# A change to a kernel

A Trainium2 kernel in raw Bass. Each change is traced through the code before it is run; then its result is given, and at the end why.

## The inputs

From the reference program:

~~~python
D_MODEL = 1024
BATCH = 1
SEQ = 512
DEPTH = 2
HEAD_DIM = 64
N_Q_HEADS = 8
N_KV_HEADS = 2
GQA_GROUP = N_Q_HEADS // N_KV_HEADS
WINDOW = 128
ROPE_THETA = 10000.0
RET_HEADS = 4
RET_QK_DIM = 128
RET_V_DIM = 2 * RET_QK_DIM
RET_CHUNK = 128
RET_THETA = 10000.0
D_FF = 4 * D_MODEL
EPS = 1e-6
ATT_Q = N_Q_HEADS * HEAD_DIM
ATT_KV = N_KV_HEADS * HEAD_DIM
RET_QK = RET_HEADS * RET_QK_DIM
RET_V = RET_HEADS * RET_V_DIM
SPLIT_SIZES = (ATT_Q, ATT_KV, ATT_KV, RET_QK, RET_QK, RET_V, RET_V, D_MODEL, D_MODEL)
W_IN = sum(SPLIT_SIZES)
SPLIT_POINTS = tuple(int(v) for v in np.cumsum(SPLIT_SIZES)[:-1])
GRID_W = 64
CTX_LEN = 256
D_MIX = D_MODEL
D_MLSTM = D_MIX // 2
D_NA = D_MIX - D_MLSTM
H_MLSTM = D_MLSTM // HEAD_DIM
H_NA = D_NA // HEAD_DIM
N_GATE = 4 * H_MLSTM
D_IN = 4 * D_MLSTM + 3 * D_NA + N_GATE
MLSTM_CHUNK = 64
NA_ROWS_MAX = 8
NA_COLS = 16
D_FF_2 = 4 * D_MODEL
N_MOD = 6
ROPE_BASE = 10000.0
F_BIAS_LO = 3.0
F_BIAS_HI = 6.0
_drawn_inputs = setup_inputs
def setup_inputs(seed=0):
    out = dict(first_inputs(seed))
    for name, value in second_inputs(seed + 1).items():
        if name != "x":
            out[name + "_2"] = value
    return out
def setup_inputs(seed=0):
    import zlib
    import numpy as np
    out = dict(_drawn_inputs(seed))
    spreads = {}
    factors = {'sinks': 6.938,
     'norm1_g_2': 5.777,
     'mlstm_norm_g_2': 8.0,
     'rpb_2': 8.0,
     'norm2_g_2': 4.381,
     'final_g_2': 2.844}
    for name, (base, spread) in spreads.items():
        noise = np.random.default_rng([zlib.crc32(name.encode()), seed]).standard_normal(out[name].shape)
        drawn = base * np.exp(spread * noise) if base else spread * noise
        out[name] = jnp.asarray(drawn.astype(out[name].dtype))
    for name, factor in factors.items():
        out[name] = (out[name] * factor).astype(out[name].dtype)
    return out
~~~

## The kernel

This version passes the check below. Parts that the changes do not touch are left out, as marked.

~~~python
P = 128
D_MODEL, SEQ, DEPTH = 1024, 512, 2
KT = D_MODEL // P
HALF_KT = KT // 2
TT = SEQ // P
D_FF = 4 * D_MODEL
QUARTERS = D_FF // D_MODEL
EPS = 1e-6
HEAD = 64
WINDOW = 128
ATT_HEADS, ATT_GROUPS = 8, 2
ATT_Q, ATT_KV = 512, 128
RET_HEADS, RET_QK, RET_V = 4, 128, 256
CTX = 256
ALL = CTX + SEQ
# ... lines 16 to 21 left out
RING, RAW = 4, 2
# ... lines 23 to 26 left out
SEVENS = (0,)
BLOCK_FF, HALF_BLOCKS = 4, D_FF // 512 - 2
# ... lines 29 to 75 left out
    at = np.cumsum([0, ATT_Q, ATT_KV, ATT_KV, RET_HEADS * RET_QK, RET_HEADS * RET_QK,
                    RET_HEADS * RET_V, RET_HEADS * RET_V, D_MODEL])
# ... lines 78 to 105 left out
        first = {"q": 0, "k": 512, "v": 1024, "o": 1536, "nq": 2048, "nk": 2560, "nv": 3072}
# ... lines 107 to 149 left out
def hybrid_then_dit(nc, dram, out):
# ... lines 151 to 153 left out
    F, R = mybir.dt.float32, mybir.dt.float32r
# ... lines 155 to 158 left out
    def sb(name, at, shape, dt=F):
# ... lines 160 to 187 left out
    DYN = 135 * KB
# ... lines 189 to 292 left out
    t_hi = sb("t_hi", DYN, [2, 7, ALL // 2], R)
    t_lo = sb("t_lo", DYN + 21 * KB, [2, 7, ALL // 2], R)
    t_sum = sb("t_sum", DYN + 42 * KB, [3, ALL // 2])
    hid = sb("hid", DYN + 54 * KB, [2 * ALL])
# ... lines 297 to 308 left out
    with ctx:
# ... lines 310 to 318 left out
        hi_ready, lo_ready, chunk_used = sem("hi_ready"), sem("lo_ready"), sem("chunk_used")
        bank_read = [sem(f"bank_read{j}") for j in range(RING)]
# ... lines 321 to 339 left out
        v2_ready, uhi_ready, ulo_ready = sem("v2_ready"), sem("uhi_ready"), sem("ulo_ready")
# ... lines 341 to 352 left out
        token_sums, tokens_hi, tokens_lo = sem("token_sums"), sem("tokens_hi"), sem("tokens_lo")
        seventh_ready, seventh_read = sem("seventh_ready"), sem("seventh_read")
# ... lines 355 to 374 left out
        X, C = slice(CTX, ALL), slice(0, CTX)
        FIRST_MOD = 2 * DEPTH
# ... lines 377 to 385 left out
        RB_X, RB_C = 5, 6
# ... lines 387 to 414 left out
        def sevens_before(L):
            return sum(l in SEVENS for l in range(L))
        def tiles_before(L):
            return DEPTH * N_MLP + sum(KT if l in SEVENS else N_MLP for l in range(L))
        def squares_before(L):
            return (DEPTH + L) * N_MLP
        def wide_half(need_ctx):
            return (ALL if need_ctx else SEQ) // 2
        def pair_of(L, b, m):
            return b * BLOCK_FF + (sevens_before(L) * HALF_BLOCKS * BLOCK_FF + m)
        def sums_of(L, b, e):
# ... lines 426 to 432 stand in the diff
            return [(hp, c, t) for hp in range(H2 // 2) for c, n in ((0, TT), (1, CT if need_ctx else 0)) for t in range(n)]
        def x_units(u, units):
            return sum(1 for hp, c, t in units[:u] if not c)
        def place(u, need_ctx):
            return (2 if need_ctx else 3) * u + 1
        def tiles_after(u, units, need_ctx, late, late_last):
            end = [4 * c + 3 + (late if c + 1 < N_TILES else late_last) for c in range(N_TILES)]
# ... lines 440 to 489 left out
        def _(pool):
            def lower(g, j):
                pool.wait_ge(hi_ready, g * RING + (j + 1))
                for a in range(0, KT * P, LOWER):
                    c = slice(a, a + LOWER)
                    last = nc.gpsimd.tensor_tensor(w_lo[:, j, c], w_raw[:, j % RAW, c], w_hi[:, j, c].bitcast(F), ALU.subtract)
# ... lines 496 to 594 left out
        def _(pe):
# ... lines 596 to 603 left out
            def arrive(g, j, more=0):
                pe.wait_ge(lo_ready, g * RING + (j + 1 + more))
                pe.wait_ge(bank_read[j], g + 2)
            def first_chunk(g, j, n):
# ... lines 608 to 614 left out
                last.then_inc(chunk_used, 1)
# ... lines 616 to 622 left out
            def chunk(g, j, rhs_hi, rhs_lo, pads=0):
                arrive(g, j, pads)
                product(g, j, ps[:, j, :], rhs_hi, rhs_lo).then_inc(chunk_used, 1 + pads)
# ... lines 626 to 650 left out
            with pe.Fori(0, DEPTH) as l:
# ... lines 652 to 697 left out
                half(0, 1).then_inc(chunk_used, 1)
                pe.wait_ge(v_done, l + 1)
                for u in range(N_ATT):
# ... lines 701 to 718 left out
                    if c < N_ATT:
                        half(j, 1).then_inc(chunk_used, 1)
# ... lines 721 to 771 left out
                half(0, 1).then_inc(chunk_used, 1)
# ... lines 773 to 782 left out
                for j in range(RING):
# ... lines 784 to 786 left out
                    product(g0 + G_WA, j, ps[:, 4 + j, :], o_hi, o_lo, range(4, 8)).then_inc(chunk_used, 1)
# ... lines 788 to 792 left out
                with pe.Fori(0, 2) as i:
                    for j in range(RING):
# ... lines 795 to 802 left out
                        last.then_inc(chunk_used, 1)
# ... lines 804 to 811 left out
                def down(q):
                    with pe.Fori(0, 2) as i:
                        for j in range(RING):
# ... lines 815 to 821 left out
                            last.then_inc(chunk_used, 1)
# ... lines 823 to 843 left out
            def sums_2(n, need_ctx):
                second = tokens_of(parts_of(need_ctx)[1])
                for one in range(2):
# ... lines 847 to 850 left out
                    for t in second:
                        last = nc.tensor.matmul(ps[:, 7, t:t + 1], squares_2[one * (KT - 1)][:, t * P:(t + 1) * P], ones[:, 0:1],
                                                start=(one == 0 and t == second[0]), stop=(one == 1), skip_group_check=True)
                last.then_inc(sq_used, 1)
            def spread_2(n, need_ctx):
                second = tokens_of(parts_of(need_ctx)[1])
                pe.wait_ge(diag_ready, n + 1)
                nc.tensor.matmul(ps[:, AHEAD_2[n - FIRST_MOD - 1], 0:len(second) * P], ones, diag_2[:, second[0]:ST, :].rearrange("p t q -> p (t q)"),
# ... lines 859 to 899 left out
            def normed(g, j, need_ctx):
                arrive(g, j)
                for k in range(KT):
                    last = blocks_2(j, k, c_hi[:, k, :], c_lo[:, k, :], need_ctx)
                last.then_inc(chunk_used, 1)
            def first_normed(g, need_ctx, n):
                first, second = parts_of(need_ctx)
                def first_block(j, k):
                    if k == 0:
                        arrive(g, j)
                    block_2(ps[:, 4 + j, 0:CTX] if need_ctx else ps[:, j, 0:CTX], j, k, c_hi[:, k, :], c_lo[:, k, :], first)
                ahead_ramp(n, need_ctx, [(j, k) for j in range(RING - 1) for k in range(KT)], first_block)
                for k in range(KT):
                    pe.wait_ge(hlo_ready, tiles_at(n, second) + k + 1)
                    for j in range(RING - 1):
                        last = block_2(ps[:, j, :] if need_ctx else ps[:, j, CTX:SEQ], j, k, c_hi[:, k, :], c_lo[:, k, :], second)
                        if k == KT - 1:
                            last.then_inc(chunk_used, 1)
                normed(g, RING - 1, need_ctx)
            def hidden_chunk(g, j, done, need_ctx):
                arrive(g, j)
                for k in range(KT):
                    pe.wait_ge(ulo_ready, done + (k + 1))
                    last = blocks_2(j, k, u2_hi[:, k, :], u2_lo[:, k, :], need_ctx)
                last.then_inc(chunk_used, 1)
            def hidden_down(g, q, L, need_ctx):
# ... lines 926 to 936 stand in the diff
                    nc.tensor.matmul(ps[:, bank, 0:wide], hi[:, w], t_l, start=False, stop=False, skip_group_check=True)
# ... lines 938 to 977 stand in the diff
                    up_after_sevens(L, b, g + b * 2, need_ctx)
                    down_by_sevens(L, b, g + b * 2, need_ctx)
                up_after_sevens(L, HALF_BLOCKS, g + 2 * HALF_BLOCKS, need_ctx)
                for j in range(RING):
                    normed(g + 2 * HALF_BLOCKS + 1, j, need_ctx)
            def hidden_last(g, L, n, need_ctx):
                first, second = parts_of(need_ctx)
                done = tiles_before(L) + (0 if L in SEVENS else (QUARTERS - 1) * KT)
                for j in range(RING):
                    hidden_chunk(g, j, done, need_ctx)
                for j in range(RING - 2):
                    hidden_chunk(g + 1, j, done, need_ctx)
                for j in range(RING - 2, RING):
                    arrive(g + 1, j)
# ... lines 992 to 994 left out
                for j in range(RING - 2, RING):
                    for k in range(KT):
                        last = block_2(ps[:, j, 0:second.stop - second.start], j, k, u2_hi[:, k, :], u2_lo[:, k, :], second)
# ... lines 998 to 1003 left out
                    last.then_inc(chunk_used, 1)
# ... lines 1005 to 1010 left out
            def attention(L, need_ctx, first, g0):
                def blocks(p):
                    return 2 * KT if has_ctx(p, need_ctx) and (L, p) != (1, 2) else KT
                def parts(p, a):
                    g, j, end = g0 + p // RING, p % RING, blocks(p)
                    if a >= end:
                        return
                    if a == 0:
                        pe.wait_ge(lo_ready, g * RING + j + 1)
                        if p >= 2:
                            pe.wait_ge(bank_read[(p - 2) % RING], g0 + (p - 2) // RING + 3)
                    if a == KT and p >= 1:
                        pe.wait_ge(bank_read[(p - 1) % RING], g0 + (p - 1) // RING + 3)
                    for i in range(a, a + 4):
                        last = one_block(p, i)
                    if a + 4 == end:
                        last.then_inc(chunk_used, 1)
# ... lines 1028 to 1034 left out
                def finish(p):
                    if p in BY_TOKEN:
                        src = zm[:, Z_TILES.index(p) % 2, :] if STREAM_2[p][0] == "v" else zn[:, :]
                        to_tokens(src, L * len(BY_TOKEN) + BY_TOKEN.index(p), p % 2, 2)
                def roped(*tiles):
                    pe.wait_ge(rope_2, L * len(ROTATED) + max(ROTATED.index(AT[one]) for one in tiles) + 1)
# ... lines 1041 to 1057 left out
                for k in range(KT):
                    pe.wait_ge(hlo_ready, tiles_at(FIRST_MOD + 2 * L, X) + k + 1)
                    for p in range(2):
                        last = one_block(p, k)
                        if k == KT - 1:
                            last.then_inc(chunk_used, 1)
                for p in range(2, FILLS[0][0]):
                    for q in range(blocks(p) // 4):
                        parts(p, 4 * q)
# ... lines 1067 to 1074 left out
                for v in range(SLOTS):
# ... lines 1076 to 1078 left out
                    second = max(1, n // 2 - 1)
                    third = min(n - 1, second + max(1, n // 4))
# ... lines 1081 to 1104 left out
            def neighborhood(L, need_ctx, g0, parts, finish):
# ... lines 1106 to 1194 left out
                for i, u in enumerate(rest):
                    if u + 1 < len(units):
                        scores(u + 1)
                    if i:
                        share = early[(i - 1) * len(early) // (len(rest) - 1):i * len(early) // (len(rest) - 1)]
                        for c, k, part in share:
# ... lines 1201 to 1205 left out
                            if (c, k, part) == early[0]:
                                last.then_inc(chunk_used, 3)
# ... lines 1208 to 1221 left out
                for c in range(2):
                    for part in both:
                        last = out_block(c, KT - 1, part)
                    last.then_inc(chunk_used, 1)
                for c in range(2, KT - 2):
# ... lines 1227 to 1236 left out
                    last.then_inc(chunk_used, 1)
# ... lines 1238 to 1244 left out
                for c in range(KT - 2, KT):
# ... lines 1246 to 1254 left out
                    last.then_inc(chunk_used, 1)
# ... lines 1256 to 1297 left out
            def mlstm_results(L, v, first):
# ... lines 1299 to 1304 left out
                fresh = [True, True]
# ... lines 1306 to 1363 left out
        def _(act):
# ... lines 1365 to 1574 left out
            def ahead_tail(n, need_ctx, L, col, done):
                first, second = parts_of(need_ctx)
# ... lines 1577 to 1618 left out
            def normed(n, second, L, col):
                for k in range(KT):
                    act.wait_ge(hf_ready, tiles_at(n, X) - FIRST_H * KT + (k + 1))
                    at = L * ADA + col + k
                    nc.scalar.activation(c_hi[:, k, second], hf_2[:, k % 2, second], ACT.Identity, bias=mod[:, 0, at:at + 1]).then_inc(hhi_ready, 1)
# ... lines 1624 to 1651 left out
            def gate_columns(L):
# ... lines 1653 to 1656 left out
                nc.scalar.activation(wkey_t[:, :, :, :], weight[:, :, 0:2, 0:H2], ACT.Copy).then_inc(key_copied, 1)
            def attention(L, need_ctx, first, g0):
                heads = (ST - first) * 2
                def take(p, then_split=True):
# ... lines 1661 to 1663 left out
                    act.wait_ge(chunk_used, g * RING + (j + 1))
                    if kind in ("q", "k", "v", "nv"):
                        z = Z_TILES.index(p)
                        if z >= 2:
                            before = Z_TILES[z - 2]
                            if before in ROTATED:
                                act.wait_ge(rope_2, L * len(ROTATED) + ROTATED.index(before) + 1)
                            else:
                                act.wait_ge(bank_read[before % RING], g0 + before // RING + 3)
                    if kind in ("q", "k"):
                        if has_ctx(p, need_ctx):
                            nc.scalar.activation((qm if kind == "q" else km)[:, hp, C], c_bank, ACT.Copy)
                        nc.scalar.activation(zm[:, z % 2, X], x_bank, ACT.Copy).then_inc(bank_read[j], 1)
                    elif kind == "v":
                        nc.scalar.activation(zm[:, z % 2, C], c_bank, ACT.Copy)
                        nc.scalar.activation(zm[:, z % 2, X], x_bank, ACT.Copy).then_inc(z_ready, 1)
                    elif kind == "nv":
# ... lines 1681 to 1684 left out
                        nc.scalar.activation(zn[:, X].rearrange("p (c r) -> p c r", r=GRID_ROWS),
                                             x_bank.rearrange("p (r c) -> p c r", c=GRID_W), ACT.Copy).then_inc(z_ready, 1)
# ... lines 1687 to 1690 left out
                    elif kind in ("nq", "nk"):
# ... lines 1692 to 1699 left out
                        nc.scalar.activation(one, bank, ACT.Copy).then_inc(bank_read[j], 1)
# ... lines 1701 to 1717 left out
                def keys_by_token(hp):
# ... lines 1719 to 1721 left out
                    nc.scalar.activation(k_tok[:, :, :].rearrange("p t d -> p (t d)"), ps[:, 3:5, :].rearrange("p b t -> p (b t)")[:, 0:ALL],
                                         ACT.Copy, scale=HEAD ** -0.5).then_inc(ktok_copied, 1)
                def squares_of(hp):
                    act.wait_ge(ln_p, (L * PAIRS + hp) * 2 + 1)
                    nc.scalar.activation(hq[:, first:ST, :, :], hs[:, hp % 2, first:ST, :, :], ACT.Square).then_inc(ln_a, 1)
# ... lines 1727 to 1729 left out
                def upper(hp):
                    act.wait_ge(yu_ready, L * 4 + (hp + 1))
                    nc.scalar.activation(ym_hi[:, hp, first * P:ALL], qm[:, hp, first * P:ALL], ACT.Copy).then_inc(yhi_ready, 1)
# ... lines 1733 to 1791 left out
                def context_scores(u):
# ... lines 1793 to 1798 left out
                    nc.scalar.activation(sn[:, u % 2, :, NA_KEYS:NA_KEYS + CTX], ps[:, 3:5, NA_KEYS:NA_KEYS + CTX], ACT.Copy,
                                         scale=HEAD ** -0.5).then_inc(nsc_done, 1)
                def by_key(u):
# ... lines 1802 to 1805 left out
                    nc.scalar.activation(pn[:, :, 0:wide], ps[:, 5:7, 0:wide], ACT.Copy).then_inc(pt_copied, 1)
                def output_upper(u):
                    hp, c, t = units[u]
                    act.wait_ge(pv_ready, unit0 + (u + 1))
                    if c:
                        nc.scalar.activation(yn_hi[hp][:, C], ps[:, 7, 0:CTX], ACT.Copy).then_inc(ohi_ready, 1)
                        return
                    nc.scalar.activation(by_row(yn_hi[hp][:, X]), by_column(ps[:, 7, :]), ACT.Copy).then_inc(ohi_ready, 1)
# ... lines 1814 to 1848 left out
            for L in range(DEPTH):
# ... lines 1850 to 1855 left out
                normed(FIRST_MOD + 2 * L, X, L, 0)
# ... lines 1857 to 1861 left out
                normed(FIRST_MOD + 2 * L + 1, parts_of(need_ctx)[1], L, 3 * KT)
                lo = first * P
                def up_2(q):
                    with act.Fori(0, 2) as i:
                        g = g0 + q * 4 + i + G_UP
                        for j in range(RING):
                            act.wait_ge(chunk_used, g * RING + (j + 1))
# ... lines 1869 to 1872 left out
                            act.wait_ge(v2_ready, q * KT + i * 4 + (squares_before(L) + j + 1))
                            nc.scalar.activation(u2_hi[:, ds(i * 4 + j, 1), lo:ALL].rearrange("p o t -> p (o t)"), hf_2[:, j % 2, lo:ALL], ACT.Copy).then_inc(uhi_ready, 1)
                def split_parts(g, j, pair):
                    act.wait_ge(chunk_used, g * RING + (j + 1))
                    act.wait_ge(part_sums, pair * 4 + 4)
                    nc.scalar.activation(s_hi[j][:, :], s_raw[:, :], ACT.Copy).then_inc(parts_hi, 1)
                    nc.scalar.activation(w_hi[:, j, :], w_raw[:, j % RAW, :], ACT.Copy).then_inc(hi_ready, 1)
# ... lines 1880 to 1905 stand in the diff
                    positive(g, 0)
                    split(g, 0)
                    block_of_sevens(L, 0, g)
                    with act.Fori(1, HALF_BLOCKS) as b:
                        block_of_sevens(L, b, g + b * 2)
                    last, two, before = g + 2 * HALF_BLOCKS, 2 * wide_half(need_ctx), (QUARTERS - 1) * KT
                    for i in range(KT):
                        at, j = last + i // RING, i % RING
                        if i:
                            if i >= 2:
                                act.wait_ge(ulo_ready, tiles_before(L) + i - 1)
                            positive(at, j)
                            split(at, j)
                        act.wait_ge(v2_ready, squares_before(L) + before + i + 1)
                        nc.scalar.activation(u2_hi[:, i, lo:ALL], hid[:, i % 2 * two:(i % 2 + 1) * two], ACT.Copy).then_inc(uhi_ready, 1)
# ... lines 1921 to 1929 left out
                done = g0 + G_UP + 4 * QUARTERS - 2
                for k in range(KT - 2):
                    split(done + k // RING, k % RING)
                    square_2(k, 0 if need_ctx else CT, done)
                ahead_tail(FIRST_MOD + 2 * L + 2, need_ctx, L + 1, 0, done)
        @block.vector
        def _(dve):
# ... lines 1937 to 1948 left out
            def lower(n, k, gain):
                dve.wait_ge(hhi_ready, n * KT + (k + 1))
                nc.vector.scalar_tensor_tensor(h_lo[:, k, :], x[:, k, :], gain[:, k:k + 1], h_hi[:, k, :].bitcast(F),
                                               ALU.mult, ALU.subtract).then_inc(hlo_ready, 1)
# ... lines 1953 to 1971 left out
            with dve.Fori(0, DEPTH) as l:
# ... lines 1973 to 1985 left out
                def rope(n, g, j, cos, sin, dst):
                    dve.wait_ge(bank_read[j], g + 3)
                    if not isinstance(n, int) or n:
# ... lines 1989 to 2015 left out
                def output_lower(u):
# ... lines 2017 to 2020 left out
                    nc.vector.tensor_tensor(o_lo[at], ps[rows, 7, 0:2 * P].rearrange("p (e q) -> p e q", e=2),
                                            o_hi[at].bitcast(F), ALU.subtract).then_inc(olo_ready, 1)
# ... lines 2023 to 2102 left out
                with dve.Fori(0, 2) as i:
                    g = g0 + i + G_RG
                    def ret_lower(j):
                        dve.wait_ge(rhi_ready, l * KT + i * 4 + (j + 1))
                        one = (slice(None), ds(i * 4 + j, 1), slice(None))
                        nc.vector.tensor_tensor(r_lo[one].rearrange("p o t -> p (o t)"), tmp_2[:, j % 2, :],
                                                r_hi[one].rearrange("p o t -> p (o t)").bitcast(F), ALU.subtract).then_inc(rlo_ready, 1)
                    for j in range(RING):
                        dve.wait_ge(chunk_used, g * RING + (j + 1))
# ... lines 2112 to 2126 left out
                with dve.Fori(0, 2) as i:
                    for m in range(RING):
                        (ga, ja), (gb, jb), (gy, jy) = [(g0 + i * 3 + (G_MIX + c // RING), c % RING) for c in range(3 * m, 3 * m + 3)]
                        one = (slice(None), ds(i * 4 + m, 1), slice(None))
                        for g, j, dst in ((ga, ja, stage), (gb, jb, stage_2)):
                            dve.wait_ge(chunk_used, g * RING + (j + 1))
# ... lines 2133 to 2137 left out
                        dve.wait_ge(chunk_used, gy * RING + (jy + 1))
# ... lines 2139 to 2147 left out
                        nc.vector.tensor_tensor(mix_lo[one].rearrange("p o t -> p (o t)"), tmp_2[:, m % 2, :],
                                                mix_hi[one].rearrange("p o t -> p (o t)").bitcast(F), ALU.subtract).then_inc(mlo_ready, 1)
                    dve.wait_ge(mlo_ready, l * KT + i * 4 + RING)
                for k in range(KT):
                    j = k % RING
                    dve.wait_ge(chunk_used, (g0 + G_OUT) * RING + (k + 1))
# ... lines 2154 to 2179 left out
                def up(q, i):
                    g = g0 + q * 4 + i + G_MLP
                    last_quarter = isinstance(q, int)
                    def hidden_lower(j):
                        dve.wait_ge(uhi_ready, l * N_MLP + q * KT + i * 4 + (j + 1))
                        one = (slice(None), ds(i * 4 + j, 1), slice(None))
                        nc.vector.tensor_tensor(u_lo[one].rearrange("p o t -> p (o t)"), tmp[:, j % 2, :],
                                                u_hi[one].rearrange("p o t -> p (o t)").bitcast(F), ALU.subtract).then_inc(ulo_ready, 1)
# ... lines 2188 to 2290 left out
            def ahead_tail(n, m, need_ctx, L, gain, col, g, at, x_banks, c_banks):
                a, add = n - FIRST_MOD - 1, n - FIRST_MOD
                k6, k7 = KT - 2, KT - 1
                first, second = parts_of(need_ctx)
# ... lines 2295 to 2350 left out
            def modulated(n, m, second, L, gain, col):
                if n == FIRST_MOD:
# ... lines 2353 to 2356 left out
                    parts = ((X, x[:, :, :], 0, ps[:, RB_X, :]),)
                else:
                    second_diagonal(n, second)
                    parts = ((second, x[:, :, second.start - CTX:SEQ], 0, ps[:, AHEAD_2[n - FIRST_MOD - 1], 0:second.stop - second.start]),)
# ... lines 2361 to 2411 left out
            def gate_sums(L, between, values):
# ... lines 2413 to 2439 left out
                nc.vector.tensor_tensor(gap[fw, :, :], key[fw, :, :], ends(fw, 0, ST, P - 1), ALU.subtract).then_inc(decay_v, 1)
                nc.vector.tensor_tensor(gap[bw, :, :], key[bw, :, :], ends(bw, 0, ST, 0), ALU.subtract).then_inc(decay_v, 1)
                nc.vector.tensor_tensor(gap[fq, 1:ST, :], ends(fw, 0, ST - 1, P - 1), top[fw, 1:ST, :], ALU.subtract).then_inc(decay_v, 1)
                nc.vector.tensor_tensor(gap[bq, 2:ST - 1, :], ends(bw, 3, ST, 0), top[bw, 2:ST - 1, :], ALU.subtract).then_inc(decay_v, 1)
                nc.vector.tensor_tensor(gap[bq, 0:1, :], ends(bw, 1, 2, 0), top[bw, 0:1, :], ALU.subtract).then_inc(decay_v, 1)
# ... lines 2445 to 2447 left out
            def neighborhood(L, need_ctx, first, g0):
# ... lines 2449 to 2458 left out
                def lower(u):
                    hp, c, t = units[u]
                    dve.wait_ge(ohi_ready, DEPTH * N_ATT + L * H2 + group(u, units, need_ctx) + 1)
                    if c:
                        nc.vector.tensor_tensor(yn_lo[hp][:, C], ps[:, 7, 0:CTX], yn_hi[hp][:, C].bitcast(F), ALU.subtract).then_inc(olo_ready, 1)
                        return
                    nc.vector.tensor_tensor(by_row(yn_lo[hp][:, X]), by_column(ps[:, 7, :]), by_row(yn_hi[hp][:, X].bitcast(F)),
                                            ALU.subtract).then_inc(olo_ready, 1)
# ... lines 2467 to 2503 left out
            def mlstm(L, first, g0):
# ... lines 2505 to 2591 left out
                def lower(hp):
                    c = slice(first * P, ALL)
                    dve.wait_ge(yhi_ready, L * 4 + (hp + 1))
                    nc.vector.tensor_tensor(ym_lo[:, hp, c], qm[:, hp, c], ym_hi[:, hp, c].bitcast(F), ALU.subtract).then_inc(ylo_ready, 1)
# ... lines 2596 to 2632 left out
            def add_to_stream(g, j, k, at, need_ctx):
                dve.wait_ge(chunk_used, g * RING + (j + 1))
# ... lines 2635 to 2639 left out
            def add_last(g, k, at, m, L, need_ctx, first, x_bank, c_bank):
                if k >= 2:
                    add_square_2(m, k - 1, first)
                dve.wait_ge(chunk_used, g * RING + k + 1)
# ... lines 2644 to 2652 left out
            for L in range(DEPTH):
# ... lines 2654 to 2658 left out
                dve.wait_ge(chunk_used, g0 * RING + 1)
# ... lines 2660 to 2683 left out
                def hidden(q):
                    with dve.Fori(0, 2) as i:
                        g = g0 + q * 4 + i + G_UP
                        def hidden_lower_2(j):
                            done = q * KT + i * 4 + (tiles_before(L) + j + 1)
                            dve.wait_ge(uhi_ready, done)
                            one = (slice(None), ds(i * 4 + j, 1), slice(lo, ALL))
                            nc.vector.tensor_tensor(u2_lo[one].rearrange("p o t -> p (o t)"), hf_2[:, j % 2, lo:ALL],
                                                    u2_hi[one].rearrange("p o t -> p (o t)").bitcast(F), ALU.subtract).then_inc(ulo_ready, 1)
                        for j in range(RING):
# ... lines 2694 to 2696 left out
                            nc.vector.tensor_tensor(hf_2[:, j % 2, lo:ALL], sq_2[:, j % 2, lo:ALL], sq_2[:, j % 2, lo:ALL], ALU.mult).then_inc(v2_ready, 1)
# ... lines 2698 to 2701 left out
                wide = wide_half(need_ctx)
                def part_sums_of(g, j, pair):
                    a11, a12, a21, a22 = [w_raw[:, j % RAW, a * QUAD:(a + 1) * QUAD] for a in range(4)]
                    s3, s2, s4 = [s_raw[:, a * QUAD:(a + 1) * QUAD] for a in range(3)]
                    dve.wait_ge(raw_ready[j % RAW], g * 32 + 16 * (j // RAW + 1))
                    if not isinstance(pair, int) or pair:
                        dve.wait_ge(parts_free, pair)
                    nc.vector.tensor_tensor(s3, a11, a21, ALU.subtract).then_inc(part_sums, 1)
                    nc.vector.tensor_tensor(a21, a21, a22, ALU.add).then_inc(part_sums, 1)
                    dve.wait_ge(part_sums, pair * 4 + 1)
# ... lines 2712 to 2738 stand in the diff
                    if need_ctx:
                        nc.vector.scalar_tensor_tensor(cx[:, k, :], ps[:, bank, 0:CTX], mod[:, 1, at:at + 1], cx[:, k, :], ALU.mult, ALU.add)
                    return nc.vector.scalar_tensor_tensor(x[:, k, 0:c], ps[:, bank, wide - c:wide], mod[:, 0, at:at + 1], x[:, k, 0:c], ALU.mult, ALU.add)
                def onto_second(k, bank):
# ... lines 2743 to 2790 stand in the diff
                    mlp_by_sevens(g0 + G_UP)
                else:
                    with dve.Fori(0, QUARTERS - 1) as q:
                        hidden(q)
                        with dve.Fori(0, 2) as i:
                            for j in range(RING):
                                add_to_stream(g0 + q * 4 + i + (G_UP + 2), j, i * 4 + j, L * ADA + 5 * KT, need_ctx)
                    hidden(QUARTERS - 1)
                done = g0 + G_UP + 4 * QUARTERS - 2
                for k in range(KT - 2):
                    add_last(done, k, L * ADA + 5 * KT, 2 * L + 2, L, need_ctx, 0 if need_ctx else CT, k % RING, 4 + k % RING)
                ahead_tail(FIRST_MOD + 2 * L + 2, FIRST_H + 2 * L + 2, need_ctx, L + 1, V_N1, 0, done, L * ADA + 5 * KT, (2, 3), (6, 7))
# ... lines 2803 to 2875 left out
~~~

## The check

Each version is built for the chip and then run in the instruction-level simulator with its race detector on. The run must end, and the outputs must be finite and agree with the reference within bounds. A version can fail by a data race, a semaphore race, a deadlock, NaN or inf, wrong values, a read of memory that it has not written, or a refusal by the build. The simulator fills memory that was never written with NaN and refuses most reads of bytes that still belong to an earlier tile.

## Change 1, to the kernel above

~~~diff
--- before.py
+++ after.py
@@ -426,7 +426,11 @@
             return b * 2 + (sevens_before(L) * HALF_BLOCKS * 2 + e)
         def down_at(g, m):
             return (g + 1, m + 1) if m + 1 < RING else (g + 2, 0)
-        SEVEN_BANKS = ((1, 2, 5), (3, 7, 6))
+        SEVEN_BANKS = ((1, 2, 5), (3, 7, 6), (0, 4, 5), (3, 7, 6))
+        SEVENTHS = ((0, 1), (0, 5), (1, 1), (1, 5), (0, 2), (0, 3), (0, 6), (1, 2), (0, 7), (1, 3), (1, 6), (2, 1), (1, 7), (2, 5),
+                    (2, 6), (2, 3), (2, 7), (2, 2), (3, 1), (3, 5), (3, 6), (3, 3), (3, 7), (3, 2))
+        def sevenths(L, b, m, i):
+            return b * len(SEVENTHS) + (sevens_before(L) * HALF_BLOCKS * len(SEVENTHS) + SEVENTHS.index((m, i)) + 1)
         def has_ctx(p, need_ctx):
             return need_ctx or STREAM_2[p][0] not in ("q", "o", "nq")
         def natt_units(need_ctx):
@@ -926,11 +930,9 @@
                 with pe.Fori(0, 2) as i:
                     for j in range(RING):
                         hidden_chunk(g + i, j, q * KT + tiles_before(L), need_ctx)
-            def seventh(bank, j, main, part, quad, wide, fresh, sums):
+            def seventh(bank, j, main, part, quad, wide, fresh):
                 hi, lo = (w_hi[:, j, :], w_lo[:, j, :]) if main else (s_hi[j], s_lo[j])
                 for e in range(2):
-                    if sums:
-                        pe.wait_ge(tokens_lo, sums[e])
                     w = slice(part * QUAD + e * P, part * QUAD + (e + 1) * P)
                     t_h, t_l = t_hi[:, e, quad, 0:wide], t_lo[:, e, quad, 0:wide]
                     nc.tensor.matmul(ps[:, bank, 0:wide], hi[:, w], t_h, start=(fresh and e == 0), stop=False, skip_group_check=True)
@@ -938,40 +940,82 @@
                     last = nc.tensor.matmul(ps[:, bank, 0:wide], lo[:, w], t_h, start=False, stop=(e == 1), skip_group_check=True)
                 return last
             def down_by_sevens(L, b, g, need_ctx):
-                wide = wide_half(need_ctx)
+                wide, n = wide_half(need_ctx), sums_of(L, b, 1) * 4
+                def first(m):
+                    at, j = down_at(g, m)
+                    arrive(at, j)
+                    if m == 0:
+                        pe.wait_ge(bank_read[2], g + 3)
+                        pe.wait_ge(tokens_lo, n + 1)
+                    if m == 1:
+                        pe.wait_ge(bank_read[3], g + 3)
+                    if m == 2:
+                        pe.wait_ge(bank_read[0], g + 4)
+                    if m == 3:
+                        pe.wait_ge(bank_read[2], g + 4)
+                        pe.wait_ge(seventh_read, sevenths(L, b, 1, 3))
+                    seventh(SEVEN_BANKS[m][0], j, True, 0, 0, wide, True).then_inc(seventh_ready, 1)
+                def second(m):
+                    if m == 0:
+                        pe.wait_ge(tokens_lo, n + 3)
+                    seventh(SEVEN_BANKS[m][1], down_at(g, m)[1], True, 1, 2, wide, True).then_inc(seventh_ready, 1)
+                def third(m):
+                    pe.wait_ge(seventh_read, sevenths(L, b, m, 5))
+                    seventh(SEVEN_BANKS[m][2], down_at(g, m)[1], False, 2, 3, wide, False).then_inc(seventh_ready, 1)
+                def fourth(m):
+                    pe.wait_ge(seventh_read, sevenths(L, b, m, 7))
+                    seventh(SEVEN_BANKS[m][0], down_at(g, m)[1], True, 3, 6, wide, False).then_inc(chunk_used, 1)
+                def fifth(m):
+                    if m == 0:
+                        pe.wait_ge(tokens_lo, n + 2)
+                    if m == 2:
+                        pe.wait_ge(seventh_read, sevenths(L, b, 0, 3))
+                    seventh(SEVEN_BANKS[m][2], down_at(g, m)[1], True, 2, 4, wide, True).then_inc(seventh_ready, 1)
+                def sixth(m):
+                    pe.wait_ge(seventh_read, sevenths(L, b, m, 1))
+                    if m == 0:
+                        pe.wait_ge(tokens_lo, n + 4)
+                    seventh(SEVEN_BANKS[m][0], down_at(g, m)[1], False, 1, 5, wide, False).then_inc(seventh_ready, 1)
+                def last_one(m):
+                    pe.wait_ge(seventh_read, sevenths(L, b, m, 6))
+                    seventh(SEVEN_BANKS[m][0], down_at(g, m)[1], False, 0, 1, wide, False).then_inc(seventh_ready, 1)
                 normed(g + 1, 0, need_ctx)
-                for m in range(BLOCK_FF):
-                    at, j = down_at(g, m)
-                    done = pair_of(L, b, m) * 6
-                    sums = [sums_of(L, b, e) * 2 for e in range(2)]
-                    run, second, third = SEVEN_BANKS[m % 2]
-                    arrive(at, j)
-                    if m < 2:
-                        pe.wait_ge(bank_read[m + 2], g + 3)
-                    else:
-                        pe.wait_ge(bank_read[m - 1], g + 4)
-                        pe.wait_ge(seventh_read, pair_of(L, b, m - 1) * 6)
-                    seventh(run, j, True, 0, 0, wide, True, None if m else [n + 1 for n in sums]).then_inc(seventh_ready, 1)
-                    seventh(third, j, True, 2, 4, wide, True, None if m else [n + 2 for n in sums]).then_inc(seventh_ready, 1)
-                    pe.wait_ge(seventh_read, done + 1)
-                    seventh(run, j, False, 1, 5, wide, False, None).then_inc(seventh_ready, 1)
-                    pe.wait_ge(seventh_read, done + 2)
-                    seventh(third, j, False, 2, 3, wide, False, None).then_inc(seventh_ready, 1)
-                    pe.wait_ge(seventh_read, done + 3)
-                    seventh(run, j, False, 0, 1, wide, False, None).then_inc(seventh_ready, 1)
-                    seventh(second, j, True, 1, 2, wide, True, None).then_inc(seventh_ready, 1)
-                    pe.wait_ge(seventh_read, done + 5)
-                    seventh(run, j, True, 3, 6, wide, False, None).then_inc(chunk_used, 1)
+                first(0)
+                fifth(0)
+                first(1)
+                fifth(1)
+                second(0)
+                third(0)
+                sixth(0)
+                second(1)
+                last_one(0)
+                third(1)
+                fourth(0)
+                sixth(1)
+                first(2)
+                last_one(1)
+                fifth(2)
+                fourth(1)
+                sixth(2)
+                third(2)
+                last_one(2)
+                second(2)
+                fourth(2)
+                first(3)
+                fifth(3)
+                sixth(3)
+                third(3)
+                last_one(3)
+                second(3)
+                fourth(3)
             def up_after_sevens(L, b, g, need_ctx):
-                for j in range(1, RING):
-                    if j == 1:
-                        pe.wait_ge(bank_read[3], g + 2)
-                        pe.wait_ge(seventh_read, pair_of(L, b, -1) * 6)
-                    if j == 2:
-                        pe.wait_ge(seventh_read, pair_of(L, b, 0) * 6)
-                    if j == 3:
-                        pe.wait_ge(bank_read[0], g + 3)
-                    normed(g, j, need_ctx)
+                pe.wait_ge(seventh_read, sevenths(L, b - 1, 2, 3))
+                normed(g, 1, need_ctx)
+                pe.wait_ge(seventh_read, sevenths(L, b - 1, 3, 3))
+                normed(g, 2, need_ctx)
+                pe.wait_ge(bank_read[0], g + 3)
+                pe.wait_ge(seventh_read, sevenths(L, b - 1, 3, 2))
+                normed(g, 3, need_ctx)
             def mlp_by_sevens(L, g, need_ctx):
                 down_by_sevens(L, 0, g, need_ctx)
                 with pe.Fori(1, HALF_BLOCKS) as b:
@@ -1880,26 +1924,39 @@
                 def tokens_upper(L, b, e):
                     n, wide = sums_of(L, b, e), wide_half(need_ctx)
                     act.wait_ge(token_sums, n * 4 + 2)
-                    nc.scalar.activation(t_hi[:, e, 0:4, 0:wide], hid[:, 0:4 * wide].rearrange("p (q t) -> p q t", q=4), ACT.Copy).then_inc(tokens_hi, 1)
+                    nc.scalar.activation(t_hi[:, e, 1:4, 0:wide], hid[:, wide:4 * wide].rearrange("p (q t) -> p q t", q=3), ACT.Copy).then_inc(tokens_hi, 1)
                     act.wait_ge(token_sums, n * 4 + 4)
-                    nc.scalar.activation(t_hi[:, e, 4:7, 0:wide], t_sum[:, :, 0:wide], ACT.Copy).then_inc(tokens_hi, 1)
+                    nc.scalar.activation(t_hi[:, e, 5:7, 0:wide], t_sum[:, 1:3, 0:wide], ACT.Copy).then_inc(tokens_hi, 1)
+                def tokens_upper_first(L, b, e):
+                    n, wide = sums_of(L, b, e), wide_half(need_ctx)
+                    act.wait_ge(v2_ready, b * BLOCK_FF + (squares_before(L) + 2 * e + 1))
+                    nc.scalar.activation(t_hi[:, e, 0, 0:wide], hid[:, 0:wide], ACT.Copy).then_inc(tokens_hi, 1)
+                    act.wait_ge(token_sums, n * 4 + 1)
+                    nc.scalar.activation(t_hi[:, e, 4, 0:wide], t_sum[:, 0, 0:wide], ACT.Copy).then_inc(tokens_hi, 1)
                 def positive(g, j):
                     at = j % 2 * 2 * wide_half(need_ctx)
                     act.wait_ge(chunk_used, g * RING + (j + 1))
                     if need_ctx:
                         nc.scalar.activation(hid[:, at:at + CTX], ps[:, 4 + j, 0:CTX], ACT.Relu)
                     nc.scalar.activation(hid[:, at + ALL - SEQ - lo:at + ALL - lo], ps[:, j, :], ACT.Relu).then_inc(bank_read[j], 1)
+                    act.wait_ge(bank_read[j], g + 3)
+                    one = hid[:, at:at + 2 * wide_half(need_ctx)]
+                    nc.scalar.activation(one, one, ACT.Square).then_inc(v2_ready, 1)
                 def block_of_sevens(L, b, g):
-                    for j in range(1, RING):
-                        if j == 2:
-                            act.wait_ge(tokens_lo, sums_of(L, b, 1) * 2)
-                        positive(g, j)
-                        split_parts(g, j, pair_of(L, b, j - 1))
-                        if j % 2:
-                            tokens_upper(L, b, j // 2)
-                    act.wait_ge(tokens_lo, sums_of(L, b, 2) * 2)
+                    positive(g, 1)
+                    split_parts(g, 1, pair_of(L, b, 0))
+                    tokens_upper_first(L, b, 0)
+                    tokens_upper(L, b, 0)
+                    act.wait_ge(tokens_lo, sums_of(L, b, 1) * 4)
+                    positive(g, 2)
+                    tokens_upper_first(L, b, 1)
+                    split_parts(g, 2, pair_of(L, b, 1))
+                    positive(g, 3)
+                    split_parts(g, 3, pair_of(L, b, 2))
+                    tokens_upper(L, b, 1)
+                    act.wait_ge(tokens_lo, sums_of(L, b, 2) * 4)
                     positive(g + 1, 0)
-                    split_parts(g + 1, 0, pair_of(L, b, RING - 1))
+                    split_parts(g + 1, 0, pair_of(L, b, 3))
                     for m in range(BLOCK_FF):
                         split(*down_at(g, m))
                 def mlp_by_sevens(L, g):
@@ -2712,27 +2769,30 @@
                     nc.vector.tensor_tensor(s2, a22, s3, ALU.subtract).then_inc(part_sums, 1)
                     dve.wait_ge(part_sums, pair * 4 + 3)
                     nc.vector.tensor_tensor(s4, a12, s2, ALU.subtract).then_inc(part_sums, 1)
-                def squared(g, j):
-                    one = hid[:, j % 2 * 2 * wide:(j % 2 + 1) * 2 * wide]
-                    dve.wait_ge(bank_read[j], g + 3)
-                    nc.vector.tensor_tensor(one, one, one, ALU.mult).then_inc(v2_ready, 1)
+                def first_token_sum(b, e):
+                    n = sums_of(L, b, e)
+                    dve.wait_ge(v2_ready, b * BLOCK_FF + (squares_before(L) + 2 * e + 1))
+                    nc.vector.tensor_tensor(t_sum[:, 0, 0:wide], hid[:, wide:2 * wide], hid[:, 0:wide], ALU.subtract).then_inc(token_sums, 1)
+                    dve.wait_ge(tokens_hi, n * 4 + 1)
+                    nc.vector.tensor_tensor(t_lo[:, e, 0, 0:wide], hid[:, 0:wide], t_hi[:, e, 0, 0:wide].bitcast(F), ALU.subtract).then_inc(tokens_lo, 1)
+                    dve.wait_ge(tokens_hi, n * 4 + 2)
+                    nc.vector.tensor_tensor(t_lo[:, e, 4, 0:wide], t_sum[:, 0, 0:wide], t_hi[:, e, 4, 0:wide].bitcast(F),
+                                            ALU.subtract).then_inc(tokens_lo, 1)
                 def token_sums_of(b, e):
-                    n, done = sums_of(L, b, e), squares_before(L) + 2 * e
-                    b11, b12, b21, b22 = [hid[:, a * wide:(a + 1) * wide] for a in range(4)]
+                    n = sums_of(L, b, e)
+                    b12, b21, b22 = [hid[:, a * wide:(a + 1) * wide] for a in range(1, 4)]
                     t1, t2, t4 = [t_sum[:, a, 0:wide] for a in range(3)]
-                    dve.wait_ge(v2_ready, b * BLOCK_FF + (done + 1))
-                    nc.vector.tensor_tensor(t1, b12, b11, ALU.subtract).then_inc(token_sums, 1)
-                    dve.wait_ge(v2_ready, b * BLOCK_FF + (done + 2))
+                    dve.wait_ge(v2_ready, b * BLOCK_FF + (squares_before(L) + 2 * e + 2))
                     nc.vector.tensor_tensor(b12, b22, b12, ALU.subtract).then_inc(token_sums, 1)
                     dve.wait_ge(token_sums, n * 4 + 1)
                     nc.vector.tensor_tensor(t2, b22, t1, ALU.subtract).then_inc(token_sums, 1)
                     dve.wait_ge(token_sums, n * 4 + 3)
                     nc.vector.tensor_tensor(t4, b21, t2, ALU.subtract).then_inc(token_sums, 1)
-                    dve.wait_ge(tokens_hi, n * 2 + 1)
-                    nc.vector.tensor_tensor(t_lo[:, e, 0:4, 0:wide], hid[:, 0:4 * wide].rearrange("p (q t) -> p q t", q=4),
-                                            t_hi[:, e, 0:4, 0:wide].bitcast(F), ALU.subtract).then_inc(tokens_lo, 1)
-                    dve.wait_ge(tokens_hi, n * 2 + 2)
-                    nc.vector.tensor_tensor(t_lo[:, e, 4:7, 0:wide], t_sum[:, :, 0:wide], t_hi[:, e, 4:7, 0:wide].bitcast(F),
+                    dve.wait_ge(tokens_hi, n * 4 + 3)
+                    nc.vector.tensor_tensor(t_lo[:, e, 1:4, 0:wide], hid[:, wide:4 * wide].rearrange("p (q t) -> p q t", q=3),
+                                            t_hi[:, e, 1:4, 0:wide].bitcast(F), ALU.subtract).then_inc(tokens_lo, 1)
+                    dve.wait_ge(tokens_hi, n * 4 + 4)
+                    nc.vector.tensor_tensor(t_lo[:, e, 5:7, 0:wide], t_sum[:, 1:3, 0:wide], t_hi[:, e, 5:7, 0:wide].bitcast(F),
                                             ALU.subtract).then_inc(tokens_lo, 1)
                 def onto_first(k, bank):
                     at, c = L * ADA + 5 * KT + k, wide - (CTX if need_ctx else 0)
@@ -2743,48 +2803,90 @@
                     at = L * ADA + 5 * KT + k
                     return nc.vector.scalar_tensor_tensor(x[:, k, SEQ - wide:SEQ], ps[:, bank, 0:wide], mod[:, 0, at:at + 1], x[:, k, SEQ - wide:SEQ],
                                                           ALU.mult, ALU.add)
-                def sevens_onto(b, g, m):
-                    at, j = down_at(g, m)
-                    done = pair_of(L, b, m) * 6
-                    run, second, third = SEVEN_BANKS[m % 2]
-                    dve.wait_ge(seventh_ready, done + 1)
-                    onto_first(2 * m, run).then_inc(seventh_read, 1)
-                    dve.wait_ge(seventh_ready, done + 2)
-                    onto_second(2 * m + 1, third).then_inc(seventh_read, 1)
-                    dve.wait_ge(seventh_ready, done + 3)
-                    onto_second(2 * m, run).then_inc(seventh_read, 1)
-                    dve.wait_ge(seventh_ready, done + 4)
-                    dve.wait_ge(seventh_read, done + 3)
-                    onto_second(2 * m, third).then_inc(seventh_read, 1)
-                    dve.wait_ge(seventh_ready, done + 5)
-                    onto_second(2 * m + 1, run).then_inc(seventh_read, 1)
-                    if m == 0:
-                        squared(g + 1, 0)
-                    dve.wait_ge(seventh_ready, done + 6)
-                    onto_first(2 * m, second).then_inc(seventh_read, 1)
-                    dve.wait_ge(chunk_used, at * RING + (j + 1))
-                    onto_first(2 * m + 1, run).then_inc(bank_read[j], 1)
+                def onto_stream(b, g):
+                    def first(m):
+                        dve.wait_ge(seventh_ready, sevenths(L, b, m, 1))
+                        onto_first(2 * m, SEVEN_BANKS[m][0]).then_inc(seventh_read, 1)
+                    def second(m):
+                        dve.wait_ge(seventh_ready, sevenths(L, b, m, 2))
+                        dve.wait_ge(seventh_read, sevenths(L, b, m, 1))
+                        onto_first(2 * m, SEVEN_BANKS[m][1]).then_inc(seventh_read, 1)
+                    def third(m):
+                        dve.wait_ge(seventh_ready, sevenths(L, b, m, 3))
+                        if m:
+                            dve.wait_ge(seventh_read, sevenths(L, b, m, 6 if m > 1 else 5))
+                        onto_second(2 * m, SEVEN_BANKS[m][2]).then_inc(seventh_read, 1)
+                    def fourth(m):
+                        at, j = down_at(g, m)
+                        dve.wait_ge(chunk_used, at * RING + (j + 1))
+                        onto_first(2 * m + 1, SEVEN_BANKS[m][0]).then_inc(bank_read[j], 1)
+                    def fifth(m):
+                        dve.wait_ge(seventh_ready, sevenths(L, b, m, 5))
+                        onto_second(2 * m + 1, SEVEN_BANKS[m][2]).then_inc(seventh_read, 1)
+                    def sixth(m):
+                        dve.wait_ge(seventh_ready, sevenths(L, b, m, 6))
+                        if m < 2:
+                            dve.wait_ge(seventh_read, sevenths(L, b, m, 3))
+                        onto_second(2 * m, SEVEN_BANKS[m][0]).then_inc(seventh_read, 1)
+                    def last_one(m):
+                        dve.wait_ge(seventh_ready, sevenths(L, b, m, 7))
+                        onto_second(2 * m + 1, SEVEN_BANKS[m][0]).then_inc(seventh_read, 1)
+                    first(0)
+                    fifth(0)
+                    first(1)
+                    fifth(1)
+                    second(0)
+                    third(0)
+                    sixth(0)
+                    second(1)
+                    last_one(0)
+                    third(1)
+                    fourth(0)
+                    sixth(1)
+                    first(2)
+                    last_one(1)
+                    fifth(2)
+                    fourth(1)
+                    sixth(2)
+                    third(2)
+                    last_one(2)
+                    second(2)
+                    fourth(2)
+                    first(3)
+                    fifth(3)
+                    sixth(3)
+                    third(3)
+                    last_one(3)
+                    second(3)
+                    fourth(3)
                 def block_of_sevens(b, g):
-                    for j in range(1, RING):
-                        part_sums_of(*down_at(g, j - 1), pair_of(L, b, j - 1))
-                        squared(g, j)
-                        if j % 2:
-                            token_sums_of(b, j // 2)
-                    part_sums_of(*down_at(g, RING - 1), pair_of(L, b, RING - 1))
-                    for m in range(BLOCK_FF):
-                        sevens_onto(b, g, m)
+                    def parts(m):
+                        part_sums_of(*down_at(g, m), pair_of(L, b, m))
+                    parts(0)
+                    first_token_sum(b, 0)
+                    token_sums_of(b, 0)
+                    if isinstance(b, int):
+                        first_token_sum(b, 1)
+                        parts(1)
+                        token_sums_of(b, 1)
+                        parts(2)
+                    else:
+                        parts(1)
+                        first_token_sum(b, 1)
+                        parts(2)
+                        token_sums_of(b, 1)
+                    parts(3)
+                    onto_stream(b, g)
                 def lower_tile(i):
                     dve.wait_ge(uhi_ready, tiles_before(L) + i + 1)
                     nc.vector.tensor_tensor(u2_lo[:, i, lo:ALL], hid[:, i % 2 * 2 * wide:(i % 2 + 1) * 2 * wide],
                                             u2_hi[:, i, lo:ALL].bitcast(F), ALU.subtract).then_inc(ulo_ready, 1)
                 def mlp_by_sevens(g):
-                    squared(g, 0)
                     block_of_sevens(0, g)
                     with dve.Fori(1, HALF_BLOCKS) as b:
                         block_of_sevens(b, g + b * 2)
                     last = g + 2 * HALF_BLOCKS
                     for i in range(1, KT):
-                        squared(last + i // RING, i % RING)
                         lower_tile(i - 1)
                     lower_tile(KT - 1)
                 if L in SEVENS:
~~~

### Trace

1. The hunks in order.
 - Helpers: `SEVEN_BANKS` gets four rows. `SEVENTHS` and `sevenths` number the products.
 - PE, `seventh`: loses its `sums` waits.
 - PE, `down_by_sevens` and `up_after_sevens`: a new interleaved order of products over banks 0 to 7. They touch `seventh_ready`, `seventh_read`, `tokens_lo`, `bank_read`, `chunk_used`.
 - ACT: `tokens_upper` is split, with a new `tokens_upper_first`. `positive` now squares `hid` and increments `v2_ready`. `block_of_sevens` is unrolled in a new order.
 - DVE, token sums: `squared` goes, and `first_token_sum` is split off `token_sums_of`. They touch `hid`, `t_sum`, `t_lo`, `token_sums`, `tokens_lo`.
 - DVE, stream: `sevens_onto` becomes `onto_stream`. `block_of_sevens` gets two orders, chosen by `isinstance(b, int)`. The calls of `squared` go.

2. Numbering. `SEVENTHS` holds 14 + 10 = 24 pairs, six for each of four `m`. The PE calls that increment `seventh_ready`, in order, are first 0, fifth 0, first 1, fifth 1, second 0, third 0, sixth 0, second 1, last_one 0, third 1, sixth 1, first 2, last_one 1, fifth 2, sixth 2, third 2, last_one 2, second 2, then (3,1), (3,5), (3,6), (3,3), (3,7), (3,2). `fourth` increments `chunk_used` instead. That is the list exactly, and the DVE list follows the same order, its `fourth` incrementing `bank_read[j]`. The counts agree.

3. Bank reuse in the new order. `fifth(2)` starts afresh in bank 5, last read by `third(0)`. It waits for `sevenths(L, b, 0, 3)`, which closes it. `first(3)` reuses bank 3 after `fourth(1)`. With `down_at(g, 1) = (g+1, 2)`, that read increments `bank_read[2]`, and the wait `pe.wait_ge(bank_read[2], g + 4)` covers it. Its second wait covers (1,3), bank 6, for `fifth(3)`. `second(3)` reuses bank 7, last read at (1,2), index 8. The wait for index 10 in `first(3)` covers that. Bank 0 in `first(2)` was filled by `normed(g + 1, 0, ...)`, and `bank_read[0] >= g + 4` needs its Relu. These close.

4. The square moved to ACT. `positive` increments `bank_read[j]` on the x Relu, waits `act.wait_ge(bank_read[j], g + 3)`, then squares in place. The removed DVE `squared` used the same threshold. The producer's completion is therefore awaited before the square, and `v2_ready` still rises once per tile: (g,0) to 1, (g,1) to 2, (g,2) to 3, (g,3) to 4. An ACT Square from SBUF to SBUF is a legal instruction. The removed `squared` calls have one replacement in each `positive`.

5. Token sums, e = 0, L = 0, b = 0. `sums_of` gives n = 0. DVE writes t1 (`token_sums` 1). ACT makes `tokens_hi` 1 and 2, waiting for `token_sums >= 1` before the second. DVE lowers quads 0 and 4 (`tokens_lo` 2). DVE then waits for `v2_ready` 2, rewrites b12 (2), writes t2 (3) and t4 (4). ACT's `tokens_upper` needs 2, then 4, and makes `tokens_hi` 3 and 4. DVE lowers quads 1 to 3 and 5 to 6 (`tokens_lo` 4). Could b12 be overwritten while t1 reads it? The wait for `tokens_hi >= 2` lies between them and implies `token_sums >= 1`. It closes. ACT then passes `act.wait_ge(tokens_lo, sums_of(L, b, 1) * 4)`, which is 4.

6. Do the two queues still agree on order for e = 1? Block 0 is called on DVE as `block_of_sevens(0, g)`, so `isinstance(b, int)` holds and the first branch runs:
 - DVE after e = 0: `first_token_sum(b, 1)`, `parts(1)`, `token_sums_of(b, 1)`, `parts(2)`, `parts(3)`.
 - ACT after e = 0: `positive(g, 2)`, `tokens_upper_first(L, b, 1)`, `split_parts(g, 2, pair 1)`, `positive(g, 3)`, `split_parts(g, 3, pair 2)`, `tokens_upper(L, b, 1)`.

7. Values for e = 1, n = 1.
 - ACT squares (g,2), so `v2_ready` is 3. DVE writes t1 (`token_sums` 5). ACT's `tokens_upper_first` makes `tokens_hi` 5 and 6. DVE lowers both.
 - DVE `parts(1)`: four increments (`s3`, `a21`, `s2`, `s4`) take `part_sums` from 4 to 8. ACT's `split_parts` for pair 1 needs 1 * 4 + 4 = 8 and goes on.
 - ACT `positive(g, 3)` makes `v2_ready` 4.
 - ACT `split_parts(g, 3, pair 2)` waits `act.wait_ge(part_sums, pair * 4 + 4)`, that is 12. Only `parts(2)` supplies the last four.
 - DVE is in `token_sums_of(b, 1)`. It passes `v2_ready >= 4`, raises `token_sums` to 8, then waits `dve.wait_ge(tokens_hi, n * 4 + 3)`, that is 7. `tokens_hi` stands at 6. The seventh increment is the first activation of `tokens_upper(L, b, 1)`, which stands on ACT after the wait for 12.
 - `parts(2)` stands on DVE after `token_sums_of(b, 1)`.
 So ACT waits for DVE's `parts(2)`, and DVE waits for ACT's `tokens_upper(1)`. The Trainium skill's PSUM page calls the ScalarE and VectorE queues strict FIFO, so neither can go round its blocked wait.

8. Can another increment free either side? The printed increments of `part_sums` are the four in `part_sums_of`, and those of `tokens_hi` are in the two `tokens_upper` functions. Neither name appears on another engine in the printed code. `pair_of(0, 0, 2)` is 2 and `sums_of(0, 0, 1)` is 1, since `sevens_before(0)` is 0. The passing code avoided the cycle: there DVE ran `part_sums_of` for pair 2 at j = 3 before `token_sums_of(b, 1)`. The cycle stands.

9. The other branch, for `b` from the loop: `parts(1)`, `first_token_sum`, `parts(2)`, `token_sums_of`. There `part_sums` reaches 12 before DVE waits for `tokens_hi` 7, so it has no such cycle. `parts(2)` waits for `parts_free >= pair`, which follows from ACT's split of pair 1, earlier on ACT. Only the first block is affected, but it comes first.

10. Is anything met earlier? PE in `first(0)` waits `tokens_lo >= n + 1 = 5`. That value is reached in step 7, and quads 0 and 4 for both halves are then lowered. `second(0)` needs 7, which never comes, so PE stops too. The earlier products `first(0)`, `fifth(0)`, `first(1)`, `fifth(1)` need at most `tokens_lo` 6 and quads 0 and 4. No unordered access appears among them in the printed lines.

11. The numbering, banks and moved square close. The block 0 order does not: ACT blocks at `part_sums >= 12` and DVE at `tokens_hi >= 7`, on every schedule, whatever the data. The forecast is a hang in the first sevens block of layer 0.

Verdict before the run: it deadlocks (chance of passing: 3 in 100).

### Result

The version deadlocked.

~~~text
DeadlockException: Deadlock detected!
simulate(): machine quiescent with 38 timeline(s) still parked — deadlock:
  core 0 I-14953: parked on SemWait { wait: SyncWait { sync_type: semaphore, id: 202, ant_name: Some("part_sums"), wait_mode: sem_ge_imm, wait_value: Some(12), wait_reg: None }, receive_overhead_ns: 8 }
  core 0 I-19033: parked on SemWait { wait: SyncWait { sync_type: semaphore, id: 206, ant_name: Some("tokens_hi"), wait_mode: sem_ge_imm, wait_value: Some(7), wait_reg: None }, receive_overhead_ns: 7 }
  core 0 I-20684: parked on SemWait { wait: SyncWait { sync_type: semaphore, id: 113, ant_name: Some("lo_ready"), wait_mode: sem_ge_reg, wait_value: None, wait_reg: Some("SP_tmp_229") }, receive_overhead_ns: 0 }
  core 0 I-625: parked on SemWait { wait: SyncWait { sync_type: semaphore, id: 203, ant_name: Some("parts_hi"), wait_mode: sem_ge_reg, wait_value: None, wait_reg: Some("Pool_tmp_622") }, receive_overhead_ns: 35 }
[cut]
~~~

## Trying a fix

Step 7 found it. Its two waits are the message's: `part_sums` 12 is ACT's for pair 2, `tokens_hi` 7 is DVE's in `token_sums_of(b, 1)`. The parked `lo_ready` and `parts_hi` waits likely follow. `parts(2)` must precede `token_sums_of(b, 1)` in the first branch too.

~~~diff
--- before.py
+++ after.py
@@ -2869,6 +2869,6 @@
                         first_token_sum(b, 1)
                         parts(1)
+                        parts(2)
                         token_sums_of(b, 1)
-                        parts(2)
                     else:
                         parts(1)
~~~

`parts(2)` now raises `part_sums` to 12 before DVE waits for `tokens_hi` 7, so ACT can reach `tokens_upper(L, b, 1)`. Its `parts_free` wait of 2 follows ACT's split of pair 1, which needs only `part_sums` 8 and the earlier `first_token_sum`. No count or space changes. The main risk is a race or a late wait in the new product order that the hang hid; the printed bank and token waits close. Chance of passing: 86 in 100.

The patched version passed the check.

The passing run confirms that the order of `parts(2)` was the fault; it was not run on a chip. The patch cures it. Block 0's `token_sums_of(b, 1)` now stands behind `parts(2)` and its `raw_ready` wait. ACT's order could be mended instead. The forecast's "needs only `part_sums` 8 and the earlier `first_token_sum`" omits the `chunk_used` wait in `split_parts`; its `parts_free` claim guesses at left-out Pool lines.

## Why change 1 failed

The rule that decides the case is that the increment a wait needs must not stand, in an in-order queue, behind a wait that depends on something later in the waiter's own queue. The code gives the two orders, and the Trainium skill's PSUM page gives strict FIFO for ScalarE and VectorE, so a chip would hang too. Before the change, DVE ran `part_sums_of` for pair 2 ahead of its waits for the `tokens_hi` increments that ACT made after splitting that pair.

The trace in hindsight. The forecast was right. Step 7 decided it, by setting the two crossed waits side by side.

Step 9 is false in its numbers: "There `part_sums` reaches 12 before DVE waits for `tokens_hi` 7" gives block 0's values. In looped block b of layer 0 they are 16b + 12 and 8b + 7, so 28 and 15 at b = 1. Its conclusion about the order still holds. The `v2_ready` values in steps 4, 5 and 7 are likewise false as absolute counts: the waits add `squares_before(L)`, which is `(DEPTH + L) * N_MLP`, so 2 * `N_MLP` in layer 0. The differences between them, and the argument, stand.

Step 9's remark on `parts_free` rests on left-out lines, as do the weights that step 10 takes to have arrived. The failing run did not get past PE's `second(0)`, so it did not test the later bank reuse of step 3. The patched version runs through it and passes.

To carry over. When a change reorders calls on two in-order engines that signal each other, write both orders side by side for every branch, here the unrolled first block and the looped ones. Check that no increment one engine awaits stands behind a wait for something later in its own queue.
